# A change to a kernel

A Trainium2 kernel in Tile. Each change is traced through the code before it is run; then its result is given, and at the end why.

## The inputs

From the reference program:

~~~python
D_MODEL = 1024
BATCH = 1
SEQ = 512
DEPTH = 2
CHUNK = 64
Q_BLOCK = 128
HEAD_DIM = 64
N_HEADS_TOTAL = D_MODEL // HEAD_DIM
N_HEADS_B = N_HEADS_TOTAL // 4
N_HEADS_A = (N_HEADS_TOTAL - N_HEADS_B) // 2
N_HEADS_C = N_HEADS_TOTAL - N_HEADS_A - N_HEADS_B
DIFF_QK_DIM = HEAD_DIM // 2
DIFF_V_DIM = HEAD_DIM
WIDTH_A = N_HEADS_A * HEAD_DIM
WIDTH_B = N_HEADS_B * DIFF_V_DIM
WIDTH_C = N_HEADS_C * HEAD_DIM
B_QK_WIDTH = N_HEADS_B * 2 * DIFF_QK_DIM
D_MIX = WIDTH_A + WIDTH_B + WIDTH_C
IN_COLS = 3 * WIDTH_A + 2 * B_QK_WIDTH + WIDTH_B + 3 * WIDTH_C
LEFT_CHUNKS = 8
BAND = (LEFT_CHUNKS + 1) * CHUNK
REL_CLIP = 128
D_FF = 2816
NORM_EPS = 1e-6
NEG_INF = -1e30
FFN_RESIDUAL_WEIGHT = 0.5
N_META = 16
GROUP_HEAD_DIM = 64
D_MIX_2 = D_MODEL
ATTN_HEADS = 8
ATTN_HEAD_DIM = 64
D_ATTN = ATTN_HEADS * ATTN_HEAD_DIM
D_CONV = D_MIX_2 // 4
D_SC = D_MIX_2 - D_ATTN - D_CONV
CONV_KERNEL = 31
SC_KERNEL = 3
FFN_KERNEL = 3
RMS_EPS = 1e-6
LN_EPS = 1e-5
D_IN = sum(IN_SPLITS)
def setup_inputs(seed=0):
    out = dict(first_inputs(seed))
    for name, value in second_inputs(seed + 1).items():
        if name != "x":
            out[name + "_2"] = value
    return out
def setup_inputs(seed=0):
    import zlib
    import numpy as np
    out = dict(_drawn_inputs(seed))
    spreads = {}
    factors = {'diff_lambda_q1': 2.984,
     'diff_lambda_k1': 7.104,
     'a_dw_b_2': 4.28,
     'a_ln_g_2': 2.871,
     'a_ln_b_2': 8.0}
    for name, (base, spread) in spreads.items():
        noise = np.random.default_rng([zlib.crc32(name.encode()), seed]).standard_normal(out[name].shape)
        drawn = base * np.exp(spread * noise) if base else spread * noise
        out[name] = __import__('jax').numpy.asarray(drawn.astype(out[name].dtype))
    for name, factor in factors.items():
        out[name] = (out[name] * factor).astype(out[name].dtype)
    return out
~~~

## The kernel

This version passes the check below. Parts that the changes do not touch are left out, as marked.

~~~python
from contextlib import ExitStack
import math
import concourse.bass as bass
import concourse.tile as tile
from concourse import mybir
from concourse._compat import with_exitstack
F32 = mybir.dt.float32
F32R = mybir.dt.float32r
BF16 = mybir.dt.bfloat16
ACTF = mybir.ActivationFunctionType
ALU = mybir.AluOpType
PSUM = bass.MemoryType.PSUM
D = 1024
KC = 8
DFF = 2816
NFF = 22
T0 = 16
TALL = 528
# ... lines 19 to 22 left out
BIG = 1e30
# ... lines 24 to 40 left out
def block_stack_kernel(ctx: ExitStack, tc: tile.TileContext, x_in, meta_in, vec_in, lam_in, wup1, wdn1, wqk1,
                       wv1, wo1, strip_a, wqk2, wv2, wcv2, wpw2, wo2, wup2, wdn2, c_ident, c_stripb,
                       c_cmask, c_fstrip, c_tri, c_sel, c_selc, out, n_sub=99):
    nc = tc.nc
    act, dve, pe, pool = nc.scalar, nc.vector, nc.tensor, nc.gpsimd
    one = ctx.enter_context(tc.tile_pool(name="one", bufs=1))
    wp = ctx.enter_context(tc.tile_pool(name="wp", bufs=1))
    hp = ctx.enter_context(tc.tile_pool(name="hp", bufs=42))
    sp = ctx.enter_context(tc.tile_pool(name="sp", bufs=6))
    ps = ctx.enter_context(tc.tile_pool(name="ps", bufs=1, space=PSUM))
    def half(dt=F32, name="h"):
        return hp.tile([128, HB], dt, tag="h", name=name)
    small_bufs = {"mn": 8, "ls": 6, "rl": 6, "rt": 6, "rt_s": 4, "lf": 6, "nl": 4}
    def small(shape, name="sm"):
        return sp.tile(shape, F32, tag=name, bufs=small_bufs.get(name, 2), name=name)
    bank_tags = {"acc": 3, "s": 2, "t": 2, "o": 1}
# ... lines 57 to 67 stand in the diff
    identb = one.tile([128, 128], BF16, name="identb")
    cmask = one.tile([128, 128], BF16, name="cmask")
    onec = one.tile([128, 1], F32, name="onec")
    zeroc = one.tile([128, 1], F32, name="zeroc")
    epsc = one.tile([128, 2], F32, name="epsc")
    sel2 = one.tile([128, 2], F32, name="sel2")
    selc = one.tile([128, 8], F32, name="selc")
    lamc = one.tile([128, 2 * DEPTH], F32, name="lamc")
    def V(name, l, i=0, n=1):
        c = VCOL[name, l] + i
        return vec[:, c:c + n]
    def wunit(src, n):
        raw = wp.tile([128, 1056], F32, tag="wr", bufs=2, name="wr")
        nc.sync.dma_start(out=raw[:, :n], in_=src)
        hi = wp.tile([128, 1056], F32R, tag="wh", bufs=4, name="wh")
        act.activation(out=hi[:, :n], in_=raw[:, :n], func=ACTF.Copy)
        lo = wp.tile([128, 1056], F32R, tag="wl", bufs=4, name="wl")
        dve.tensor_tensor(out=lo[:, :n], in0=raw[:, :n], in1=hi[:, :n].bitcast(F32), op=ALU.subtract)
        return hi, lo
    def mm3(o, w, wsl, x, xsl, start, stop):
        wh, wl = w
        xh, xl = x
        pe.matmul(out=o, lhsT=wh[wsl], rhs=xh[xsl], start=start, stop=False)
        pe.matmul(out=o, lhsT=wh[wsl], rhs=xl[xsl], start=False, stop=False)
        pe.matmul(out=o, lhsT=wl[wsl], rhs=xh[xsl], start=False, stop=stop)
# ... lines 93 to 106 left out
    HALF = {b: (Half(0, b), Half(1, b)) for b in (1, 2)}
    def rows_to_rb(h, acc, dest_sbuf, scale, eps_col):
        nb = 3 if h.meta else 2
        st = bank("t")
# ... lines 111 to 114 left out
        sq = small([128, 3], "rt_s")
        act.activation(out=sq[:, :nb], in_=st[:, :nb], func=ACTF.Sqrt, scale=scale,
                       bias=epsc[:, eps_col:eps_col + 1])
        r = small([128, 3], "rt")
        dve.reciprocal(out=r[:, :nb], in_=sq[:, :nb])
# ... lines 120 to 131 left out
        rb = half(name="rb")
# ... lines 133 to 141 left out
    def split_half(opnd, h, g, chunk_hook=None):
        acc = None
        for c in range(KC):
# ... lines 145 to 147 left out
            gs = g(c)
# ... lines 149 to 154 left out
        for c in range(KC):
            xs = xT[:, c, h.g]
            sq = half(name="sq")
            act.activation(out=sq[:, h.c], in_=xs, func=ACTF.Square)
            if acc is None:
                acc = sq
            else:
                dve.tensor_tensor(out=acc[:, h.c], in0=acc[:, h.c], in1=sq[:, h.c], op=ALU.add)
        opnd.r[h.i], opnd.rb[h.i] = rows_to_rb(h, acc, True, 1.0 / D, 0)
# ... lines 164 to 168 left out
    def evac_out(res, h, c, p):
        sq = half(name="sqo")
        act.activation(out=sq[:, h.c], in_=p[:, h.c], func=ACTF.Square)
        f = half(name="f")
        act.activation(out=f[:, h.c], in_=p[:, h.c], func=ACTF.Copy, scale=res.gpost(c))
        res.f[h.i, c] = f
        if h.i not in res.acc:
            res.acc[h.i] = sq
        else:
            a = res.acc[h.i]
            dve.tensor_tensor(out=a[:, h.c], in0=a[:, h.c], in1=sq[:, h.c], op=ALU.add)
    def boundary(res, h, opnd, hn, gnext):
        _, rp = rows_to_rb(h, res.acc[h.i], False, 1.0 / D, 0)
        def upd(c):
            f = res.f[h.i, c]
            dve.tensor_tensor(out=f[:, h.c], in0=f[:, h.c], in1=rp[:, h.c], op=ALU.mult)
            dve.tensor_tensor(out=xT[:, c, h.g], in0=xT[:, c, h.g], in1=f[:, h.c], op=ALU.add)
        if opnd is None:
            for c in range(KC):
                upd(c)
                nc.sync.dma_start(out=out[:, c, h.lo - T0 if h.i else 0:h.hi - T0],
# ... lines 190 to 202 stand in the diff
        hid = {}
        with ExitStack() as st:
            fp = st.enter_context(tc.tile_pool(name="fp", bufs=1))
            def full(dt=F32, name="fz"):
                return fp.tile([128, TALL], dt, tag="fz", bufs=4, name=name)
            def hidden(ft):
                if ft not in hid:
                    hid[ft] = (fp.tile([128, TALL], F32R, tag="hid", bufs=44, name="hh"),
# ... lines 211 to 213 left out
            def evac1(key, h, p):
                ft, is_up = key
# ... lines 216 to 227 left out
            def evac2(key, h, p):
                ft, is_up = key
# ... lines 230 to 251 left out
            evac = evac1 if conv_w is None else evac2
# ... lines 253 to 264 left out
            res = Result(gpost)
# ... lines 266 to 274 left out
            for ft in range(KC - 2):
                pp = [abank(True), abank(True)]
# ... lines 277 to 282 left out
            fa, fb = KC - 2, KC - 1
            ws = {}
# ... lines 285 to 295 left out
            evac_out(res, H[1], fb, p)
            p = abank(True)
            for n, j in enumerate((2, 0, 1)):
                w = ws[fa, 2] if j == 2 else dn_unit(fa, j)
                dn_mm(w, j, H[1], p, n == 0, n == 2)
            evac_out(res, H[1], fa, p)
            boundary(res, H[1], nxt[1], HN[1], nxt[2])
# ... lines 303 to 327 stand in the diff
            sc = scale(key)
            t = half(name="qt")
            dve.tensor_tensor(out=t[:, h.c], in0=p[:, h.c], in1=opnd.rb[h.i][:, h.c], op=ALU.mult)
            act.activation(out=qh[:, h.g], in_=t[:, h.c], func=ACTF.Copy, scale=sc)
            dve.scalar_tensor_tensor(out=ql[:, h.g], in0=t[:, h.c], scalar=sc, in1=qh[:, h.g].bitcast(F32),
                                     op0=ALU.mult, op1=ALU.subtract)
        return evac
    def v_proj(opnd, us, tbs, width, get_v, extra=None):
        for (h, a, b, rcol) in tbs:
# ... lines 337 to 346 left out
            vt = get_v(a)
# ... lines 348 to 356 left out
    def mmqk(o, q, qs, k, ks, p0, kk, extra=None):
# ... lines 358 to 366 left out
    def head_rows(h):
        return slice(64 * (h % 2), 64 * (h % 2) + 64)
    UP, DN = slice(0, 64), slice(64, 128)
    def mixer1(l, opnd, gpost, nxt):
        H = HALF[1]
        li = 0.8 - 0.6 * math.exp(-0.3 * l)
# ... lines 373 to 389 stand in the diff
                ev = qk_evac(opnd, dst, lambda key: qs if key == 0 else 1.0)
                for j in range(2):
                    lin_group([(j, wunit(wqk1[l, 2 * g + j], KC * 128))], opnd, H, ev, False)
                return dst
            def proj_first():
                dsts, units = {}, []
                for g in range(2):
                    dsts[g] = {j: (L(name="qh"), L(name="ql")) for j in range(2)}
# ... lines 398 to 410 stand in the diff
                return vt[hv // 4, tb][:, (hv % 4) * 128:(hv % 4) * 128 + 128]
            def transposed(src, n, pt, qb):
                nk = n // 128
                tp = bank("t")
                for kb in range(nk):
                    pe.transpose(tp[:, kb * 128:kb * 128 + 128], src[:, kb * 128:kb * 128 + 128], ident)
                ph, pl = pt
# ... lines 418 to 422 left out
            def new_pt():
                return (mp.tile([128, 4, 256], F32R, tag="pt", bufs=4, name="pth"),
                        mp.tile([128, 4, 256], F32R, tag="pt", bufs=4, name="ptl"))
            def pv(hv, pr, pt):
                o = bank("o")
                nk = 2 * pr + 2
                for kb in range(nk):
                    q0 = 128 if kb == nk - 1 else 0
                    for j in range(2):
                        pe.matmul(out=o[:, q0:256], lhsT=vsl(hv, kb), rhs=pt[j][:, kb, q0:256],
                                  start=kb == 0 and j == 0, stop=kb == nk - 1 and j == 1)
# ... lines 434 to 441 stand in the diff
                dve.tensor_tensor(out=yl[a, cs], in0=t[UP, 0:256], in1=o[DN, 0:256], op=ALU.add)
# ... lines 443 to 451 stand in the diff
                            s = bank("s")
                            mmqk(s[:, :n], d[0], qcols(qb), d[1], slice(T0, T0 + n), p0, 64,
                                 [(s[:, n - 128:n], identb, cmask)])
                            be = work("be")
                            act.activation(out=be[:, :n], in_=s[:, :n], func=ACTF.Sigmoid)
                            nb = work("nb")
                            act.activation(out=nb[:, :n], in_=s[:, :n], func=ACTF.Sigmoid, scale=-1.0)
# ... lines 459 to 464 left out
            def softmax_part(s, n, stp, sc_out):
                mn = small([128, 1], "mn")
                dve.tensor_tensor_reduce(out=sc_out[:, :n], in0=s[:, :n], in1=stp[:, 512 - n:512], scale=1.0,
                                         scalar=3.0e38, op0=ALU.add, op1=ALU.min, accum_out=mn)
                lsum = small([128, 1], "ls")
                act.activation(out=sc_out[:, :n], in_=sc_out[:, :n], func=ACTF.Exp, scale=-1.0, bias=mn,
                               accum_out=lsum)
# ... lines 472 to 484 stand in the diff
                            s = bank("s")
                            mmqk(s[:, :n], d[0], qcols(qb), d[1], slice(T0, T0 + n), p0, 64)
                            sc = work("sc")
                            rl = softmax_part(s, n, stp, sc)
                            dve.tensor_scalar(out=sc[:, :n], in0=sc[:, :n], scalar1=rl, scalar2=None, op0=ALU.mult)
                            transposed(sc, n, pt, qb)
                        y_out(pv(10 + h, pr, pt), h, g, pr)
            def att_b(g, d, yb):
                for h in (2 * g, 2 * g + 1):
# ... lines 494 to 496 left out
                    for pr in range(2):
                        pt = new_pt()
                        for qb in (2 * pr, 2 * pr + 1):
                            n = 128 * (qb + 1)
                            sc, rl = [], []
# ... lines 502 to 518 left out
            def subln(g, yb):
                sq = work("bsq")
# ... lines 521 to 525 left out
                rs = small([128, 8], "bs")
                act.activation(out=rs, in_=st_[:, 0:8], func=ACTF.Sqrt, scale=1.0 / 64, bias=epsc[:, 0:1])
                r = small([128, 8], "br")
                dve.reciprocal(out=r, in_=rs)
                for hf in range(2):
                    rp = bank("t")
                    for j in range(2):
                        tb = 2 * hf + j
                        R = half(name="bR")
# ... lines 535 to 542 stand in the diff
                    act.activation(out=yh[:, cs], in_=t[:, 0:256], func=ACTF.Copy, scale=1.0 - li)
                    dve.scalar_tensor_tensor(out=yl[:, cs], in0=t[:, 0:256], scalar=1.0 - li,
                                             in1=yh[:, cs].bitcast(F32), op0=ALU.mult, op1=ALU.subtract)
            d = {}
            dd = proj_first()
            d[0], d[1] = dd[0], dd[1]
            proj_v(0)
            att_c(0, d[0])
            d[2] = proj_pair(2)
            proj_v(1)
            att_c(1, d[1])
            d[3] = proj_pair(3)
            att_c(2, d[2])
            d[4] = proj_pair(4)
# ... lines 557 to 601 stand in the diff
                tb = 0 if a == 0 else (a - 16) // 128 + 1
                f = small([128, 8], "lf")
                lf[tb] = f
                t = small([128, 8], "lft")
                dve.scalar_tensor_tensor(out=t[:n], in0=p[:n, 256:264], scalar=r, in1=V("b_forget_2", l, 0, 8)[:n],
                                         op0=ALU.mult, op1=ALU.add)
                e = small([128, 8], "lfe")
                act.activation(out=e[:n], in_=t[:n], func=ACTF.Abs)
                act.activation(out=e[:n], in_=e[:n], func=ACTF.Exp, scale=-1.0)
                act.activation(out=e[:n], in_=e[:n], func=ACTF.Ln, bias=1.0)
                dve.scalar_tensor_tensor(out=f[:n], in0=t[:n], scalar=0.0, in1=e[:n], op0=ALU.min, op1=ALU.subtract)
            def proj_v(g):
                w = 264 if g == 0 else 256
# ... lines 615 to 621 stand in the diff
            def vsl(h, tb):
                m = TB[tb][1] - TB[tb][0]
                return vt[h // 4, tb][:m, (h % 4) * 128:(h % 4) * 128 + 128]
            def build_f():
                tri = work("tri")
                nc.sync.dma_start(out=tri, in_=c_tri)
                FA = mp.tile([128, TALL], F32R, tag="F", bufs=2, name="FA")
                FB = mp.tile([128, TALL], F32R, tag="F", bufs=2, name="FB")
# ... lines 630 to 639 left out
                for (c0, c1) in ((0, HB), (HB, TALL)):
# ... lines 641 to 646 left out
                                  start=n == 0, stop=n == len(tbs) - 1)
                    m = c1 - c0
                    act.activation(out=FA[0:8, c0:c1], in_=p[0:8, :m], func=ACTF.Copy)
                    act.activation(out=FB[64:72, c0:c1], in_=p[0:8, :m], func=ACTF.Copy)
                    dve.tensor_tensor(out=FA[32:40, c0:c1], in0=p[0:8, :m], in1=FA[0:8, c0:c1].bitcast(F32),
                                      op=ALU.subtract)
# ... lines 653 to 667 stand in the diff
                        pt = [mp.tile([128, nkb, W], F32R, tag="pt", bufs=4, name="pt") for _ in range(2)]
                        for qb in ((0, 1, 2) if pr == 0 else (3, 4)):
                            a, b = TB[qb]
                            m, n = b - a, b
                            sc = work("sc")
                            segs = [(0, n)] if n <= 512 else [(0, HB), (HB, n)]
# ... lines 674 to 691 left out
                            rl = small([128, 1], "rl")
# ... lines 693 to 697 left out
                            t0 = bank("t") if qb == 4 else None
# ... lines 699 to 701 left out
                            for kb in range(1, qb + 1):
                                pe.transpose(tp[:, (kb - 1) * 128:kb * 128], sc[:m, TB[kb][0]:TB[kb][1]], ident[:m, :m])
                            act.activation(out=pt[0][0:16, 0, q0:q0 + m], in_=tm[0:16, off:off + m], func=ACTF.Copy)
                            dve.tensor_tensor(out=pt[1][0:16, 0, q0:q0 + m], in0=tm[0:16, off:off + m],
                                              in1=pt[0][0:16, 0, q0:q0 + m].bitcast(F32), op=ALU.subtract)
                            if qb:
                                tv = tp[:, :qb * 128].rearrange("p (a b) -> p a b", b=128)
                                po = pt[0][:, 1:qb + 1, q0:q0 + 128]
# ... lines 710 to 715 stand in the diff
                            q0 = max(TB[kb][0] - g0, 0)
                            for j in range(2):
                                pe.matmul(out=o[:, q0:W], lhsT=vsl(h, kb), rhs=pt[j][:km, kb, q0:W],
# ... lines 719 to 746 stand in the diff
                        pe.matmul(out=mu[:, :h.n], lhsT=onesm[:, 0:128], rhs=ys[j][:, h.g], start=j == 0, stop=j == 1)
                    for j in range(2):
                        dve.tensor_tensor(out=ys[j][:, h.g], in0=ys[j][:, h.g], in1=mu[:, :h.n], op=ALU.subtract)
                    acc = half(name="lacc")
                    act.activation(out=acc[:, h.c], in_=ys[0][:, h.g], func=ACTF.Square)
                    sq = half(name="lsq")
                    act.activation(out=sq[:, h.c], in_=ys[1][:, h.g], func=ACTF.Square)
                    dve.tensor_tensor(out=acc[:, h.c], in0=acc[:, h.c], in1=sq[:, h.c], op=ALU.add)
                    _, rp = rows_to_rb(h, acc, False, 1.0 / 256, 1)
# ... lines 756 to 758 left out
                for j in range(2):
                    act.activation(out=ys[j], in_=ys[j], func=ACTF.Silu, scale=V("a_ln_g_2", l, j),
                                   bias=V("a_ln_b_2", l, j))
                    ah, al = L(name="ah"), L(name="al")
                    act.activation(out=ah, in_=ys[j], func=ACTF.Copy)
                    dve.tensor_tensor(out=al, in0=ys[j], in1=ah.bitcast(F32), op=ALU.subtract)
                    ops.append((ah, al))
                w = wunit(wpw2[l], 512)
                for ft in range(2):
                    for h in H:
                        p = bank("acc")
                        for c in range(2):
# ... lines 771 to 845 stand in the diff
            h = HALF[1][i]
            nc.sync.dma_start(out=xT[:, c, h.g], in_=x_in[:, c, h.lo - T0:h.hi - T0])
    nc.sync.dma_start(out=ident, in_=c_ident)
    nc.sync.dma_start(out=xT[:, :, 0:T0], in_=meta_in)
    nc.sync.dma_start(out=selc, in_=c_selc[:, 0:8])
    nc.sync.dma_start(out=sel2, in_=c_selc[:, 8:10])
# ... lines 852 to 861 left out
    for l in range(DEPTH):
# ... lines 863 to 866 left out
        pr = small([128, 64], "lamp")
# ... lines 868 to 887 left out
    opnd = Operand()
# ... lines 889 to 891 left out
    for i, (kind, l) in enumerate(subs):
        if i + 1 < len(subs):
            k2, l2 = subs[i + 1]
            nopnd = Operand()
            nxt = (HALF[blk_of(k2)], nopnd, lambda c, k2=k2, l2=l2: V(pre[k2], l2, c))
        else:
            nopnd = None
            nxt = (HALF[blk_of(kind)], None, None)
# ... lines 900 to 910 left out
        opnd = nopnd
# ... lines 912 to 951 left out
    qk, wv, wo, stp = [], [], [], []
# ... lines 953 to 970 left out
        rb = np.concatenate([g["rel_bias"][l], np.full((6, 1), -BIG, f32)], 1)
        stp.append(rb[:, idx])
    a["wqk1"], a["wv1"], a["wo1"], a["strip_a"] = map(np.stack, (qk, wv, wo, stp))
    qk, wv, cvu, pw, wo, up, dn = [], [], [], [], [], [], []
# ... lines 975 to 999 left out
    selc = np.zeros((128, 10), f32)
# ... lines 1001 to 1008 left out
def kernel(**inputs):
# ... lines 1010 to 1017 left out
    for name in _INS:
        a = laid[name]
        arrays[f"in_{name}_dram"] = a
        args.append(nc.dram_tensor(f"in_{name}_dram", a.shape, _mybir.dt.from_np(a.dtype), kind="ExternalInput").ap())
    args.append(nc.dram_tensor("out_0_dram", (128, 8, 512), _mybir.dt.float32, kind="ExternalOutput").ap())
# ... lines 1023 to 1027 left out
~~~

## The check

Each version is built for the chip and then run in the instruction-level simulator with its race detector on. The run must end, and the outputs must be finite and agree with the reference within bounds. A version can fail by a data race, a semaphore race, a deadlock, NaN or inf, wrong values, a read of memory that it has not written, or a refusal by the build. The simulator fills memory that was never written with NaN and refuses most reads of bytes that still belong to an earlier tile. Tile gives a tile its slot at its first write; tiles of one tag take their slots in the order in which the code first writes them, while other ready work may be reordered; a deadlock over slots is found when the kernel is built. The race detector takes semaphore waits and drains, with what follows from them, as order. Queue order serves between TensorE's matmuls and transposes, except in the row-tile case below; on another engine it does not order a compute instruction's write after an earlier compute instruction's read, whatever the distance. It also counts as data races, when nothing orders them, two engines on one PSUM bank and 32-partition quadrant, reads included; two matmuls from different row tiles of one tiling mode into one bank and quadrant; and two Pool instructions in which different Q7 cores both read or both write the same 16 partitions, the cores being counted from each operand's start partition. A wait on an engine's compute instruction covers its earlier compute instructions. Most reads of SBUF or PSUM bytes last written under another tensor's name are refused, padding included.

## Change 1, to the kernel above

~~~diff
--- before.py
+++ after.py
@@ -57,11 +57,11 @@
     def bank(tag, shape=(128, 512)):
         return ps.tile(list(shape), F32, tag=tag, bufs=bank_tags[tag], name="ps_" + tag)
     rot = [0]
-    def abank(ffn):
-        if not ffn:
+    def abank(wide):
+        if not wide:
             return bank("acc")
-        rot[0] = (rot[0] + 1) % 5
-        return bank(("acc", "s", "acc", "s", "acc")[rot[0]])
+        rot[0] = (rot[0] + 1) % 6
+        return bank(("acc", "s", "acc", "o", "acc", "s")[rot[0]])
     xT = one.tile([128, KC, TALL], F32, name="xT")
     vec = one.tile([128, NV], F32, name="vec")
     ident = one.tile([128, 128], F32, name="ident")
@@ -190,13 +190,14 @@
                                   in_=xT[:, c, max(h.lo, T0):h.hi])
         else:
             split_half(opnd, hn, gnext, upd)
-    def lin_group(units, opnd, halves, evac, ffn):
+    def lin_group(units, opnd, halves, evac, wide):
         for h in halves:
-            for key, w in units:
-                p = abank(ffn)
-                for c in range(KC):
+            pp = [abank(wide) for _ in units]
+            for c in range(KC):
+                for (key, w), p in zip(units, pp):
                     mm3(p[:, h.c], w, (slice(None), slice(c * 128, c * 128 + 128)), opnd.at(h.i, c),
                         (slice(None), h.c), c == 0, c == KC - 1)
+            for (key, w), p in zip(units, pp):
                 evac(key, h, p)
     def ffn(blk, wup, wdn, opnd, gpost, nxt, conv_w=None):
         H = HALF[blk]
@@ -303,25 +304,20 @@
     def out_proj(blk, wo, ysrc, gpost, nxt):
         H = HALF[blk]
         res = Result(gpost)
-        for ft in range(KC - 4):
-            w = wunit(wo[ft], KC * 128)
+        for f0 in (0, 4):
+            ws = {ft: wunit(wo[ft], KC * 128) for ft in range(f0, f0 + 4)}
             for h in H:
-                p = bank("acc")
-                for c in range(KC):
-                    y, sl = ysrc(c, h)
-                    mm3(p[:, h.c], w, (slice(None), slice(c * 128, c * 128 + 128)), y, (slice(None), sl),
-                        c == 0, c == KC - 1)
-                evac_out(res, h, ft, p)
-        ws = {ft: wunit(wo[ft], KC * 128) for ft in range(KC - 4, KC)}
-        for h in H:
-            for ft in range(KC - 4, KC):
-                p = bank("acc")
-                for c in range(KC):
-                    y, sl = ysrc(c, h)
-                    mm3(p[:, h.c], ws[ft], (slice(None), slice(c * 128, c * 128 + 128)), y, (slice(None), sl),
-                        c == 0, c == KC - 1)
-                evac_out(res, h, ft, p)
-            boundary(res, h, nxt[1], nxt[0][h.i], nxt[2])
+                for ft in range(f0, f0 + 4):
+                    p = bank("acc")
+                    for c in range(KC):
+                        y, sl = ysrc(c, h)
+                        mm3(p[:, h.c], ws[ft], (slice(None), slice(c * 128, c * 128 + 128)), y, (slice(None), sl),
+                            c == 0, c == KC - 1)
+                    evac_out(res, h, ft, p)
+                if f0:
+                    boundary(res, h, nxt[1], nxt[0][h.i], nxt[2])
+                elif h.i == 0:
+                    yield
     def qk_evac(opnd, dst, scale):
         def evac(key, h, p):
             qh, ql = dst[key]
@@ -373,17 +369,21 @@
         with ExitStack() as st:
             mp = st.enter_context(tc.tile_pool(name="mp", bufs=1))
             def L(dt=F32R, name="L"):
-                return mp.tile([128, TALL], dt, tag="L", bufs=18, name=name)
+                return mp.tile([128, TALL], dt, tag="L", bufs=24, name=name)
             def work(name="w"):
                 return mp.tile([128, 512], F32, tag="wk", bufs=4, name=name)
             def strip():
                 return mp.tile([128, 512], F32, tag="st", bufs=2, name="strip")
             Y = {}
-            def ytile(c):
+            def ytile(c, h):
+                if c < 3:
+                    if (c, h.i) not in Y:
+                        Y[c, h.i] = (half(F32R, "yh"), half(F32R, "yl"))
+                    return Y[c, h.i], h.c
                 if c not in Y:
-                    Y[c] = (mp.tile([128, TALL], F32R, tag="Y", bufs=16, name="yh"),
-                            mp.tile([128, TALL], F32R, tag="Y", bufs=16, name="yl"))
-                return Y[c]
+                    Y[c] = (mp.tile([128, TALL], F32R, tag="Y", bufs=10, name="yh"),
+                            mp.tile([128, TALL], F32R, tag="Y", bufs=10, name="yl"))
+                return Y[c], h.g
             def proj_pair(g):
                 dst = {0: (L(name="qh"), L(name="ql")), 1: (L(name="kh"), L(name="kl"))}
                 qs = 0.125 if g < 3 else (-(32.0 ** -0.5) if g < 5 else -0.125)
@@ -398,13 +398,13 @@
                     units += [((g, j), wunit(wqk1[l, 2 * g + j], KC * 128)) for j in range(2)]
                 flat = {(g, j): dsts[g][j] for g in range(2) for j in range(2)}
                 ev = qk_evac(opnd, flat, lambda key: 0.125 if key[1] == 0 else 1.0)
-                lin_group(units, opnd, H, ev, False)
+                lin_group(units, opnd, H, ev, True)
                 return dsts
             vt = {}
             def proj_v(g):
                 us = [wunit(wv1[l, g, j], 4 * 256) for j in range(2)]
                 def get(a):
-                    vt[g, (a - T0) // 128] = t = mp.tile([128, 512], F32R, tag="L", bufs=18, name="v")
+                    vt[g, (a - T0) // 128] = t = mp.tile([128, 512], F32R, tag="L", bufs=24, name="v")
                     return t
                 v_proj(opnd, us, [(h, a, b, j) for h in H for j, (a, b) in enumerate(h.tb)], 256, get)
             def vsl(hv, tb):
@@ -434,8 +434,7 @@
                 return o
             def y_out(o, h, c, pr):
                 a = head_rows(h)
-                yh, yl = ytile(c)
-                cs = slice(T0 + 256 * pr, T0 + 256 * pr + 256)
+                (yh, yl), cs = ytile(c, H[pr])
                 act.activation(out=yh[a, cs], in_=o[UP, 0:256], func=ACTF.Copy)
                 t = half(name="ot")
                 dve.tensor_tensor(out=t[UP, 0:256], in0=o[UP, 0:256], in1=yh[a, cs].bitcast(F32), op=ALU.subtract)
@@ -443,9 +442,9 @@
             def qcols(qb):
                 return slice(T0 + 128 * qb, T0 + 128 * qb + 128)
             def att_c(g, d):
-                for h in (2 * g, 2 * g + 1):
-                    p0 = 64 * (h % 2)
-                    for pr in range(2):
+                for pr in range(2):
+                    for h in (2 * g, 2 * g + 1):
+                        p0 = 64 * (h % 2)
                         pt = new_pt()
                         for qb in (2 * pr, 2 * pr + 1):
                             n = 128 * (qb + 1)
@@ -472,13 +471,13 @@
                 rl = small([128, 1], "rl")
                 dve.reciprocal(out=rl, in_=lsum)
                 return rl
-            def att_a(g, d):
+            def att_a(g, d, prs):
                 for h in (2 * g, 2 * g + 1):
                     p0 = 64 * (h % 2)
                     stp = strip()
                     nc.sync.dma_start(out=stp, in_=strip_a[l, h])
                     pool.tensor_scalar(out=stp, in0=stp, scalar1=-1.0, scalar2=None, op0=ALU.mult)
-                    for pr in range(2):
+                    for pr in prs:
                         pt = new_pt()
                         for qb in (2 * pr, 2 * pr + 1):
                             n = 128 * (qb + 1)
@@ -535,8 +534,7 @@
                         dve.tensor_copy(out=R[:, 0:128].rearrange("p (a b) -> p a b", a=2),
                                         in_=r[:, 2 * tb:2 * tb + 2].unsqueeze(2).to_broadcast([128, 2, 64]))
                         pe.transpose(rp[:, j * 128:j * 128 + 128], R[:, 0:128], ident)
-                    yh, yl = ytile(3 + g)
-                    cs = slice(T0 + 256 * hf, T0 + 256 * hf + 256)
+                    (yh, yl), cs = ytile(3 + g, H[hf])
                     t = half(name="bn")
                     dve.scalar_tensor_tensor(out=t[:, 0:256], in0=yb[:, cs], scalar=V("diff_subln_g", l),
                                              in1=rp[:, 0:256], op0=ALU.mult, op1=ALU.mult)
@@ -557,45 +555,61 @@
             proj_v(2)
             yb = [None, None]
             for i in range(2):
-                yb[i] = mp.tile([128, TALL], F32, tag="L", bufs=18, name="yb")
+                yb[i] = mp.tile([128, TALL], F32, tag="L", bufs=24, name="yb")
                 att_b(i, d[3 + i], yb[i])
                 d[5 + i] = proj_pair(5 + i)
                 subln(i, yb[i])
             proj_v(3)
-            att_a(0, d[5])
+            att_a(0, d[5], (0,))
             d[7] = proj_pair(7)
-            att_a(1, d[6])
-            att_a(2, d[7])
-            out_proj(1, wo1[l], lambda c, h: (Y[c], h.g), gpost, nxt)
+            att_a(1, d[6], (0,))
+            att_a(2, d[7], (0,))
+            op = out_proj(1, wo1[l], ytile, gpost, nxt)
+            for i in range(3):
+                att_a(i, d[5 + i], (1,))
+                if i == 0:
+                    next(op)
+            for _ in op:
+                pass
     def mixer2(l, opnd, gpost, nxt):
         H = HALF[2]
         TB = [(0, 16), (16, 144), (144, 272), (272, 400), (400, 528)]
         with ExitStack() as st:
             mp = st.enter_context(tc.tile_pool(name="mq", bufs=1))
             def L(dt=F32R, name="L"):
-                return mp.tile([128, TALL], dt, tag="L", bufs=18, name=name)
+                return mp.tile([128, TALL], dt, tag="L", bufs=26, name=name)
             def work(name="w"):
                 return mp.tile([128, TALL], F32, tag="wk", bufs=3, name=name)
             def cv(name="cv"):
-                return mp.tile([128, TALL], F32, tag="cv", bufs=5, name=name)
-            Y = {c: mp.tile([128, TALL], F32, tag="Y", bufs=8, name="y") for c in range(KC)}
+                return mp.tile([128, TALL], F32, tag="cv", bufs=4, name=name)
+            Yt = {}
+            def Y(c):
+                if c not in Yt:
+                    Yt[c] = L(F32, "y")
+                return Yt[c]
             fstrip = mp.tile([128, TALL], F32, tag="fs", bufs=1, name="fstrip")
             nc.sync.dma_start(out=fstrip, in_=c_fstrip)
             def proj(units, ev, grouped=False):
                 if grouped:
-                    lin_group([(k, wunit(s, KC * 128)) for k, s in units], opnd, H, ev, False)
+                    lin_group([(k, wunit(s, KC * 128)) for k, s in units], opnd, H, ev, True)
                 else:
                     for k, s in units:
                         lin_group([(k, wunit(s, KC * 128))], opnd, H, ev, False)
             dq = {}
-            def proj_pairs(gs, grouped):
+            def proj_pairs(gs, grouped, more=(), more_ev=None):
                 flat = {}
                 for g in gs:
                     dq[g] = {j: (L(name="qh"), L(name="ql")) for j in range(2)}
                     for j in range(2):
                         flat[g, j] = dq[g][j]
-                ev = qk_evac(opnd, flat, lambda key: -0.125 if key[1] == 0 else 1.0)
-                proj([((g, j), wqk2[l, 2 * g + j]) for g in gs for j in range(2)], ev, grouped)
+                qk = qk_evac(opnd, flat, lambda key: -0.125 if key[1] == 0 else 1.0)
+                def ev(key, h, p):
+                    if key[0] == "m":
+                        more_ev(key[1], h, p)
+                    else:
+                        qk(key, h, p)
+                proj([((g, j), wqk2[l, 2 * g + j]) for g in gs for j in range(2)] +
+                     [(("m", k), s) for k, s in more], ev, grouped)
             vt = {}
             lf = {}
             def forget(a, n, p, r):
@@ -615,7 +629,7 @@
                 us = [wunit(wv2[l, g, j, :, 0:4 * w], 4 * w) for j in range(2)]
                 def get(a):
                     tb = 0 if a == 0 else (a - 16) // 128 + 1
-                    vt[g, tb] = t = mp.tile([128, 512], F32R, tag="L", bufs=18, name="v")
+                    vt[g, tb] = t = mp.tile([128, 512], F32R, tag="L", bufs=26, name="v")
                     return t
                 tbs = [(H[0], 0, 16, 2)] + [(h, a, b, j) for h in H for j, (a, b) in enumerate(h.tb)]
                 v_proj(opnd, us, tbs, w, get, forget if g == 0 else None)
@@ -653,15 +667,18 @@
                     dve.tensor_tensor(out=FB[96:104, c0:c1], in0=p[0:8, :m], in1=FA[0:8, c0:c1].bitcast(F32),
                                       op=ALU.subtract)
                 return FA, FB
-            def att(g, FA, FB):
+            def att(g, prs=(0, 1), fill=lambda: None):
                 d = dq[g]
-                for h in (2 * g, 2 * g + 1):
-                    p0 = 64 * (h % 2)
-                    fbh = mp.tile([128, TALL], F32R, tag="fbh", bufs=1, name="fbh")
-                    dve.tensor_scalar(out=fbh, in0=FB.bitcast(F32), scalar1=selc[:, h:h + 1], scalar2=None,
-                                      op0=ALU.mult)
-                    a_ = head_rows(h)
-                    for pr in range(2):
+                fb = {}
+                for pr in prs:
+                    for h in (2 * g, 2 * g + 1):
+                        p0 = 64 * (h % 2)
+                        if h not in fb:
+                            fb[h] = mp.tile([128, TALL], F32R, tag="fbh", bufs=2, name="fbh")
+                            dve.tensor_scalar(out=fb[h], in0=FB.bitcast(F32), scalar1=selc[:, h:h + 1], scalar2=None,
+                                              op0=ALU.mult)
+                        fbh = fb[h]
+                        a_ = head_rows(h)
                         g0 = 0 if pr == 0 else HB
                         W = HB if pr == 0 else 256
                         nkb = 3 if pr == 0 else 5
@@ -710,6 +727,7 @@
                                 act.activation(out=po, in_=tv, func=ACTF.Copy)
                                 dve.tensor_tensor(out=pt[1][:, 1:qb + 1, q0:q0 + 128], in0=tv, in1=po.bitcast(F32),
                                                   op=ALU.subtract)
+                                fill()
                         o = bank("o")
                         for kb in range(nkb):
                             km = TB[kb][1] - TB[kb][0]
@@ -719,28 +737,34 @@
                                           start=kb == 0 and j == 0, stop=kb == nkb - 1 and j == 1)
                         t = half(name="ot")
                         act.activation(out=t[UP, 0:W], in_=o[DN, 0:W], func=ACTF.Copy)
-                        dve.tensor_tensor(out=Y[g][a_, g0:g0 + W], in0=t[UP, 0:W], in1=o[UP, 0:W], op=ALU.add)
+                        dve.tensor_tensor(out=Y(g)[a_, g0:g0 + W], in0=t[UP, 0:W], in1=o[UP, 0:W], op=ALU.add)
             def plain(dst):
                 def ev(key, h, p):
                     dve.tensor_tensor(out=dst[key][:, h.g], in0=p[:, h.c], in1=opnd.rb[h.i][:, h.c], op=ALU.mult)
                 return ev
-            def conv_branch():
-                ys = []
-                for j in range(2):
-                    t = {0: cv("av"), 1: cv("ag")}
-                    proj([(0, wcv2[l, j]), (1, wcv2[l, 2 + j])], plain(t))
-                    act.activation(out=t[1], in_=t[1], func=ACTF.Sigmoid)
-                    dve.tensor_tensor(out=t[0], in0=t[0], in1=t[1], op=ALU.mult)
-                    y = cv("cy")
-                    w = V("a_dw_w_2", l, 31 * j, 31)
-                    dve.tensor_scalar(out=y, in0=t[0], scalar1=w[:, 30:31], scalar2=V("a_dw_b_2", l, j),
-                                      op0=ALU.mult, op1=ALU.add)
-                    for s in range(1, 31):
-                        dve.scalar_tensor_tensor(out=y[:, s:], in0=t[0][:, :TALL - s], scalar=w[:, 30 - s:31 - s],
-                                                 in1=y[:, s:], op0=ALU.mult, op1=ALU.add)
-                    ys.append(y)
+            ca = {}
+            def conv_in(j):
+                ca[j] = {0: cv("av"), 1: cv("ag")}
+                return [((0, j), wcv2[l, j]), ((1, j), wcv2[l, 2 + j])]
+            def conv_ev(key, h, p):
+                i, j = key
+                dve.tensor_tensor(out=ca[j][i][:, h.g], in0=p[:, h.c], in1=opnd.rb[h.i][:, h.c], op=ALU.mult)
+            def conv_taps(j):
+                t = ca[j]
+                act.activation(out=t[1], in_=t[1], func=ACTF.Sigmoid)
+                dve.tensor_tensor(out=t[0], in0=t[0], in1=t[1], op=ALU.mult)
+                y = Y(4 + j)
+                w = V("a_dw_w_2", l, 31 * j, 31)
+                dve.tensor_scalar(out=y, in0=t[0], scalar1=w[:, 30:31], scalar2=V("a_dw_b_2", l, j),
+                                  op0=ALU.mult, op1=ALU.add)
+                for s in range(1, 31):
+                    dve.scalar_tensor_tensor(out=y[:, s:], in0=t[0][:, :TALL - s], scalar=w[:, 30 - s:31 - s],
+                                             in1=y[:, s:], op0=ALU.mult, op1=ALU.add)
+                    yield
+            def conv_tail():
                 onesm = half(name="onesm")
                 pool.memset(onesm[:, 0:128], 1.0 / 256)
+                ys = [Y(4), Y(5)]
                 for h in H:
                     mu = bank("t")
                     for j in range(2):
@@ -771,75 +795,99 @@
                             k = (ft * 2 + c) * 128
                             mm3(p[:, :h.n], w, (slice(None), slice(k, k + 128)), ops[c], (slice(None), h.g),
                                 c == 0, c == 1)
-                        act.activation(out=Y[4 + ft][:, h.g], in_=p[:, :h.n], func=ACTF.Copy)
-            def sc_branch():
-                for j in range(2):
-                    t = {0: Y[6 + j], 1: cv("scc"), 2: cv("scx")}
-                    proj([(i, wcv2[l, 4 + 2 * i + j]) for i in range(3)], plain(t))
-                    dve.tensor_tensor(out=t[1], in0=t[1], in1=t[2], op=ALU.mult)
-                    w = V("sc_conv_w_2", l, 3 * j, 3)
-                    y = cv("scy")
-                    act.activation(out=y, in_=t[1], func=ACTF.Copy, scale=w[:, 2:3])
-                    for s in (1, 2):
-                        dve.scalar_tensor_tensor(out=y[:, s:], in0=t[1][:, :TALL - s], scalar=w[:, 2 - s:3 - s],
-                                                 in1=y[:, s:], op0=ALU.mult, op1=ALU.add)
-                    dve.tensor_tensor(out=Y[6 + j], in0=Y[6 + j], in1=y, op=ALU.mult)
-            def head_norm():
-                sel = mp.tile([16, 1024], F32R, tag="pt", bufs=4, name="sel")
-                pool.dma_start(out=sel, in_=c_sel)
-                out_ = {}
-                for h in H:
-                    blocks = h.tb + ([(0, 128)] if h.meta else [])
-                    nb = len(blocks)
-                    stt = bank("t")
-                    for c in range(KC):
-                        sq = half(name="hsq")
-                        act.activation(out=sq[:, h.c], in_=Y[c][:, h.g], func=ACTF.Square)
-                        for j, (a, b) in enumerate(blocks):
-                            pe.matmul(out=stt[:, 16 * j + 2 * c:16 * j + 2 * c + 2], lhsT=sq[:, a - h.g0:b - h.g0],
-                                      rhs=sel2, start=True, stop=True)
-                    rs = small([128, 48], "hs")
-                    act.activation(out=rs[:, :16 * nb], in_=stt[:, :16 * nb], func=ACTF.Sqrt, scale=1.0 / 64,
-                                   bias=epsc[:, 0:1])
-                    r = small([128, 48], "hr")
-                    dve.reciprocal(out=r[:, :16 * nb], in_=rs[:, :16 * nb])
-                    rt = bank("t")
-                    for j, (a, b) in enumerate(h.tb):
-                        pe.transpose(rt[0:16, a - h.g0:b - h.g0], r[:, 16 * j:16 * j + 16], ident)
-                    if h.meta:
-                        pe.transpose(rt[0:16, 0:16], r[0:16, 32:48], ident[0:16, 0:16])
-                    rh, rl = half(F32R, "rh"), half(F32R, "rl")
-                    act.activation(out=rh[0:16, h.c], in_=rt[0:16, h.c], func=ACTF.Copy)
-                    dve.tensor_tensor(out=rl[0:16, h.c], in0=rt[0:16, h.c], in1=rh[0:16, h.c].bitcast(F32),
-                                      op=ALU.subtract)
-                    for c in range(KC):
-                        rb = bank("s")
-                        for j, x in enumerate((rh, rl)):
-                            pe.matmul(out=rb[:, h.c], lhsT=sel[:, c * 128:c * 128 + 128], rhs=x[0:16, h.c],
-                                      start=j == 0, stop=j == 1)
-                        dve.scalar_tensor_tensor(out=Y[c][:, h.g], in0=Y[c][:, h.g], scalar=V("head_g_2", l, c),
-                                                 in1=rb[:, h.c], op0=ALU.mult, op1=ALU.mult)
-                        if c not in out_:
-                            out_[c] = (L(name="yh"), L(name="yl"))
-                        yh, yl = out_[c]
-                        act.activation(out=yh[:, h.g], in_=Y[c][:, h.g], func=ACTF.Copy)
-                        dve.tensor_tensor(out=yl[:, h.g], in0=Y[c][:, h.g], in1=yh[:, h.g].bitcast(F32),
-                                          op=ALU.subtract)
-                return out_
-            proj_pairs([0, 1], True)
+                        act.activation(out=Y(4 + ft)[:, h.g], in_=p[:, :h.n], func=ACTF.Copy)
+            def sc_branch(j):
+                t = {0: Y(6 + j), 1: cv("scc"), 2: cv("scx")}
+                proj([(i, wcv2[l, 4 + 2 * i + j]) for i in range(3)], plain(t))
+                dve.tensor_tensor(out=t[1], in0=t[1], in1=t[2], op=ALU.mult)
+                w = V("sc_conv_w_2", l, 3 * j, 3)
+                y = cv("scy")
+                act.activation(out=y, in_=t[1], func=ACTF.Copy, scale=w[:, 2:3])
+                for s in (1, 2):
+                    dve.scalar_tensor_tensor(out=y[:, s:], in0=t[1][:, :TALL - s], scalar=w[:, 2 - s:3 - s],
+                                             in1=y[:, s:], op0=ALU.mult, op1=ALU.add)
+                dve.tensor_tensor(out=t[0], in0=t[0], in1=y, op=ALU.mult)
+            yo, sel = {}, []
+            def head_norm(cs, h):
+                while 2 * len(sel) < len(cs):
+                    t = half(F32R, "sel")
+                    pool.dma_start(out=t[0:16, 0:256], in_=c_sel[:, 256 * len(sel):256 * len(sel) + 256])
+                    sel.append(t)
+                blocks = h.tb + ([(0, 128)] if h.meta else [])
+                nb, m = len(blocks), 2 * len(cs)
+                stt = bank("t")
+                for i, c in enumerate(cs):
+                    sq = half(name="hsq")
+                    act.activation(out=sq[:, h.c], in_=Y(c)[:, h.g], func=ACTF.Square)
+                    for j, (a, b) in enumerate(blocks):
+                        pe.matmul(out=stt[:, m * j + 2 * i:m * j + 2 * i + 2], lhsT=sq[:, a - h.g0:b - h.g0],
+                                  rhs=sel2, start=True, stop=True)
+                rs = small([128, 48], "hs")
+                act.activation(out=rs[:, :m * nb], in_=stt[:, :m * nb], func=ACTF.Sqrt, scale=1.0 / 64,
+                               bias=epsc[:, 0:1])
+                r = small([128, 48], "hr")
+                dve.reciprocal(out=r[:, :m * nb], in_=rs[:, :m * nb])
+                rt = bank("t")
+                for j, (a, b) in enumerate(h.tb):
+                    pe.transpose(rt[0:m, a - h.g0:b - h.g0], r[:, m * j:m * j + m], ident)
+                if h.meta:
+                    pe.transpose(rt[0:m, 0:16], r[0:16, 2 * m:3 * m], ident[0:16, 0:16])
+                rh, rl = half(F32R, "rh"), half(F32R, "rl")
+                act.activation(out=rh[0:m, h.c], in_=rt[0:m, h.c], func=ACTF.Copy)
+                dve.tensor_tensor(out=rl[0:m, h.c], in0=rt[0:m, h.c], in1=rh[0:m, h.c].bitcast(F32), op=ALU.subtract)
+                for i, c in enumerate(cs):
+                    rb = bank("s")
+                    for j, x in enumerate((rh, rl)):
+                        pe.matmul(out=rb[:, h.c], lhsT=sel[i // 2][0:m, i % 2 * 128:i % 2 * 128 + 128], rhs=x[0:m, h.c],
+                                  start=j == 0, stop=j == 1)
+                    y = Y(c)
+                    dve.scalar_tensor_tensor(out=y[:, h.g], in0=y[:, h.g], scalar=V("head_g_2", l, c),
+                                             in1=rb[:, h.c], op0=ALU.mult, op1=ALU.mult)
+                    if c not in yo:
+                        yo[c] = (L(name="yh"), L(name="yl"))
+                    yh, yl = yo[c]
+                    act.activation(out=yh[:, h.g], in_=y[:, h.g], func=ACTF.Copy)
+                    dve.tensor_tensor(out=yl[:, h.g], in0=y[:, h.g], in1=yh[:, h.g].bitcast(F32), op=ALU.subtract)
+            def taps_filler(gens, per):
+                def fill():
+                    for _ in range(per):
+                        while gens:
+                            try:
+                                next(gens[0])
+                                break
+                            except StopIteration:
+                                gens.pop(0)
+                return fill
+            proj_pairs([0], True, conv_in(0), conv_ev)
             proj_v(0)
             FA, FB = build_f()
-            att(0, FA, FB)
+            proj_pairs([1], False)
+            t0 = [conv_taps(0)]
+            fill = taps_filler(t0, 2)
+            att(0, fill=fill)
+            proj(conv_in(1), conv_ev)
             proj_pairs([2], False)
-            att(1, FA, FB)
+            t0.append(conv_taps(1))
+            att(1, fill=fill)
+            proj_v(1)
             proj_pairs([3], False)
-            proj_v(1)
-            conv_branch()
-            att(2, FA, FB)
-            sc_branch()
-            att(3, FA, FB)
-            yo = head_norm()
-            out_proj(2, wo2[l], lambda c, h: (yo[c], h.g), gpost, nxt)
+            att(2, (0,), fill=fill)
+            sc_branch(0)
+            att(2, (1,), fill=fill)
+            while t0:
+                fill()
+            sc_branch(1)
+            conv_tail()
+            att(3, (0,))
+            for h in H:
+                head_norm([0, 1, 2, 6, 7, 4, 5], h)
+            head_norm([3], H[0])
+            op = out_proj(2, wo2[l], lambda c, h: (yo[c], h.g), gpost, nxt)
+            att(3, (1,))
+            next(op)
+            head_norm([3], H[1])
+            for _ in op:
+                pass
     nc.sync.dma_start(out=vec, in_=vec_in)
     for i in range(2):
         for c in range(KC):
~~~

### Trace

1. The diff in order.
   - `abank`: cycle of 6 that now includes PSUM tag `o` (1 bank).
   - `lin_group`: all units' banks open together, chunk loop outside.
   - `out_proj`: becomes a generator, two passes of four `wunit`s, one `yield`.
   - `mixer1`: `L` 18 to 24; `Y` 16 to 10; `ytile(c, h)` puts chunks 0 to 2 in `half` tiles; `att_c` loops swapped; `att_a` takes `prs`; tail reordered.
   - `mixer2`: `L` 26, `cv` 4, `Y(c)` lazily in tag `L`, `fbh` 2; `att` loops swapped with a `fill` hook; conv taps become a generator; `head_norm` per chunk list and half, `sel` in `half` tiles; new order at the end.

2. `abank`. The circular sequence is s, acc, o, acc, s, acc. Can one group ask for more banks than a tag has? The largest group visible has 4 units. Windows of four are (s,acc,o,acc), (acc,o,acc,s), (o,acc,s,acc), (acc,s,acc,s) and their like: at most 2 `acc` of 3, 2 `s` of 2, 1 `o` of 1. A group above 4 would also outgrow `wh` (`bufs=4`), whose tiles stay live across both halves. The FFN's call is left out, but the same limit binds it.

3. `lin_group`. Four groups accumulate interleaved. On trn2 a second `first_mm` in one bank and quadrant clears the first group's bits, as the Trainium skill's PSUM page says. Here every `p` is a separate bank, since `bank` gives [128, 512] F32, which is 2 KiB. `start` is `c == 0`, `stop` is `c == KC - 1` for each. Each evacuation follows its own last matmul. Sound.

4. `out_proj`. The only yield is at `f0 == 0`, `h.i == 0`; `next(op)` runs weights 0 to 3 and half 0. Does anything take `wh` or `wl` before resumption? Between lie `att_a(1..2,(1,))` in `mixer1` and `head_norm([3], H[1])` in `mixer2`; neither calls `wunit`. Each `op` is then exhausted, and both `boundary` calls happen with `f0 == 4`.

5. `ytile` columns. The old slice `T0 + 256 * pr` is H[pr]'s range in HALF[1]: 16..272 and 272..528. Chunks 0 to 2 return `h.c` and the others `h.g`, and `out_proj` indexes by the returned `sl`. `y_out` with `g` comes from `att_a` (chunks 0 to 2); `subln` gives 3 and 4; five chunks remain in tag `Y`, 10 tiles. Half 0 is complete for all of `att_a` before `next(op)`, and half 1 before the rest.

6. `half` slots (42). The operand's tiles are allocated on left-out lines; a likely size is 32 plus 2 `rb`. During `att_a(0, d[5], (0,))` that adds 2 Y halves and temporaries: about 38. After `proj_pair(7)` the operand is dead. At the first boundary: 6 Y halves of half 1, 12 `f` shrinking by one per chunk, 16 new operand tiles, a few temporaries: near 31. For the second boundary the Y halves are already dead, so its load is that of before.

7. `mixer1` `L` slots (24). Peak at the end: `d[5]`, `d[6]`, `d[7]` 12, v2 and v3 8, total 20. Earlier stages reach at most 17. Fits.

8. Space. `mixer1`: +6 and −6 tiles of 2112 bytes. `mixer2`: `L` +8, `Y` −8, `cv` −1, `fbh` +1. Both net zero; `pt` keeps its 5×256 maximum.

9. Taps filler and `cv`. `fill()` sits under `if qb:`, so there are 4 calls per head, two steps each. `att(0)`: 16 taps of generator 0. `att(1)`: the other 14, StopIteration, then 2 taps of generator 1. `att(2,(0,))`: 8 more, up to tap 10. At `sc_branch(0)` only `av` of j=1 is still needed later; three slots serve `scc`, `scx`, `scy`. `while t0: fill()` finishes the taps before `sc_branch(1)` and `conv_tail`. `Y(5)` is therefore whole when `mu` is formed.

10. `mixer2` `L` slots (26). After `att(0)`: v0 5, dq1 4, Y0, Y4. Through `att(1)`: at most 17. Before `conv_tail`: dq3 4, v1 5, seven Y: 16, then +4 for `ah`/`al`: 20, back to 16. `att(3,(0,))` adds Y3: 17.
   `head_norm` of seven chunks on H[0] wants 14 more: 31 against 26. Is that a deadlock?

11. Following it: chunks 0, 1, 2, 6 take 8 slots (25), chunk 7's `yh` takes the 26th, its `yl` waits. What can run? The `rb` banks are released by the in-place multiply into `y`, which needs no `L` slot, so all seven H[0] multiplies go on. H[1]'s pass reuses existing `yo` for chunks 0, 1, 2, 6: `if c not in yo`. Its `yl` is the last reader of those Y tiles, so four slots return. They serve the waiting `yl`, then chunk 4's pair, then chunk 5's `yh`. Chunk 7 then finishes in H[1] and frees Y7, and so on. `half`, `t`, `s` and the small tags have no first write stuck behind the waiting `L` writes in this stretch.
    After all seven: 4 + 5 + Y3 + 14 = 24. `head_norm([3], H[0])` adds 2, total 26, exactly full. `att(3,(1,))` writes the existing Y3 and needs none. No cycle, given that other ready work may pass a waiting first write.

12. `head_norm` indexing. `stt` column `m*j + 2*i`, transposed as `r[:, m*j:m*j+m]`, meta rows from `2*m:3*m`: 28..42 for m=14, inside 48. Row 2i of `rt` belongs to `cs[i]`; `sel[i//2]` columns `i%2*128` are chunk i of `c_sel`, whose rows 2i and 2i+1 are the pair the old code used. For `[3]`, i=0, m=2: rows 0 and 1. Four sel tiles cover 1024 columns; 256 fit in 272. The DMA writes rows 0..15 and the read takes 0..m−1. It is issued from Pool, where the skill's DMA page puts casts to float32r.

13. `att` swap. Both heads' `fbh` are live in 2 slots; `att(3,(1,))` rebuilds them. `FA`, `FB` are now closure names assigned from `build_f()` before the first call. The local `t0` inside `att` does not touch the outer list. Y3's half 0 gets both heads' rows before `head_norm([3], H[0])`; half 1 before H[1].

14. Keys: `("m", (i, j))` goes to `conv_ev`, integer-first keys to `qk`. No mismatch.

15. Weighing. No wrong index or unwritten read appears. The riskiest point is the `L` pool at 26, closed by `if c not in yo` in H[1] with releases of the early Y tiles; the remaining doubt is that and the unseen operand size. The forecast is a pass.

Verdict before the run: it passes the check (chance of passing: 81 in 100).

### Result

The version passed the check.

## Why change 1 passed

A near version deadlocked:

~~~text
DeadlockException: Deadlock detected!
Tile kh_7393 (needed by I-7492, InstActivation from kernel.py::327) is waiting for a slot of tag 'L' of pool 'mp' (bufs=18); all of that tag's slots are held by kh_6534, kh_7006, kl_6535, kl_7007, qh_6532, qh_7004, qh_7391, ql_6533, ql_7005, ql_7392, v_6140, v_6168, v_6196, v_6224, v_7208, v_7236, v_7264, v_7292.
Tile wh_8309 (needed by I-8310, InstActivation from kernel.py::83) is waiting for a slot of tag 'wh' (without tag= or offset=, a tile's tag is its name) of pool 'wp' (bufs=4); all of that tag's slots are held by wh_7827, wh_7833, wh_7839, wh_7845.
[cut]
~~~

From that version to this one (the hunks that bear on the fault; 3 others are left out):

~~~diff
--- before.py
+++ after.py
@@ -370,5 +370,5 @@
             mp = st.enter_context(tc.tile_pool(name="mp", bufs=1))
             def L(dt=F32R, name="L"):
-                return mp.tile([128, TALL], dt, tag="L", bufs=18, name=name)
+                return mp.tile([128, TALL], dt, tag="L", bufs=24, name=name)
             def work(name="w"):
                 return mp.tile([128, 512], F32, tag="wk", bufs=4, name=name)
@@ -376,9 +376,13 @@
                 return mp.tile([128, 512], F32, tag="st", bufs=2, name="strip")
             Y = {}
-            def ytile(c):
+            def ytile(c, h):
+                if c < 3:
+                    if (c, h.i) not in Y:
+                        Y[c, h.i] = (half(F32R, "yh"), half(F32R, "yl"))
+                    return Y[c, h.i], h.c
                 if c not in Y:
-                    Y[c] = (mp.tile([128, TALL], F32R, tag="Y", bufs=16, name="yh"),
-                            mp.tile([128, TALL], F32R, tag="Y", bufs=16, name="yl"))
-                return Y[c]
+                    Y[c] = (mp.tile([128, TALL], F32R, tag="Y", bufs=10, name="yh"),
+                            mp.tile([128, TALL], F32R, tag="Y", bufs=10, name="yl"))
+                return Y[c], h.g
             def proj_pair(g):
                 dst = {0: (L(name="qh"), L(name="ql")), 1: (L(name="kh"), L(name="kl"))}
@@ -401,5 +405,5 @@
                 us = [wunit(wv1[l, g, j], 4 * 256) for j in range(2)]
                 def get(a):
-                    vt[g, (a - T0) // 128] = t = mp.tile([128, 512], F32R, tag="L", bufs=18, name="v")
+                    vt[g, (a - T0) // 128] = t = mp.tile([128, 512], F32R, tag="L", bufs=24, name="v")
                     return t
                 v_proj(opnd, us, [(h, a, b, j) for h in H for j, (a, b) in enumerate(h.tb)], 256, get)
@@ -554,5 +556,5 @@
             yb = [None, None]
             for i in range(2):
-                yb[i] = mp.tile([128, TALL], F32, tag="L", bufs=18, name="yb")
+                yb[i] = mp.tile([128, TALL], F32, tag="L", bufs=24, name="yb")
                 att_b(i, d[3 + i], yb[i])
                 d[5 + i] = proj_pair(5 + i)
~~~

The near version stuck at the end of `mixer1`. `att_a(0, d[5], (0,))` comes before `d[7] = proj_pair(7)`, while `att_a(i, d[5 + i], (1,))` reads `d[5]` only afterwards. So all four tiles of `d[5]` live on across the projection.

Tag `L` then holds four tiles each of `d[5]`, `d[6]` and `d[7]`, plus four `v` tiles each of groups 2 and 3, because `pv(10 + h, pr, pt)` reads heads 10 to 15. That is 12 + 8 = 20 slots.

The near version gave 18. Its message lists qh/ql/kh/kl_6532 to 6535, the set 7004 to 7007, eight `v` tiles, and `qh_7391` and `ql_7392`: 4 + 4 + 8 + 2 = 18. `kh_7393` waits, yet the release of each held slot needs an `att_a(i, d[5 + i], (1,))`, whose `s`, `wk` and `pt` tiles take their slots in code order after those of `att_a(2, d[7], (0,))`, and that call reads `kh_7393`. The wait of `wh_8309` is likely a follow-on of the stuck work.

`tag="L", bufs=24` keeps this version right, with four slots spare. In `ytile`, chunks 0 to 2 move to `half` tiles and tag `Y` falls from 16 to 10, which returns exactly the six tiles that `L` gains. That the space was needed is likely, but not run.

The deciding rule, that a tile waits until a slot of its tag is released, comes from the message.

On a chip. No chip run of this version is shown, and a pass in the simulator leaves that open.

The trace in hindsight. Step 7 decided it: `d[5]`, `d[6]`, `d[7]` at 12 plus v2 and v3 at 8 give 20 of 24, the very set the near version's message lists, short by two at 18. Step 6 rests on a guessed operand size ("a likely size is 32 plus 2 `rb`"), step 12 on the unseen contents of `c_sel`, and step 2 leaves the FFN call unseen. The pass settles that the `half` pool suffices and that `mixer2`'s 26 slots, which step 10 shows wanting 31 at first and step 11 recovering through H[1]'s releases, make no cycle.

To carry over. When one half of a consumer is moved behind a later producer, recount the tag's live tiles at that producer: every tile the postponed half still reads keeps its slot, and the sum must fit `bufs`, unless other ready work may pass the waiting first write and release slots, as H[1]'s pass does in step 11.
